# A change to a kernel

A Trainium2 kernel in raw Bass. Each change is traced through the code before it is run; then its result is given, and at the end why.

## The inputs

From the reference program:

~~~python
D_MODEL = 1024
BATCH = 1
SEQ = 256
DEPTH = 2
HEAD_DIM = 64
N_HEADS_DIFF = 4
N_HEADS_DIL = 6
N_HEADS_MOBA = 6
N_HEADS_MIX = N_HEADS_DIFF + N_HEADS_DIL + N_HEADS_MOBA
MIX_WIDTH = N_HEADS_MIX * HEAD_DIM
DIFF_HALF = HEAD_DIM // 2
ROPE_THETA = 500000.0
ROPE_FRACTION = 4
DILATED_PAIRS = ((128, 1), (512, 4), (2048, 16))
MOBA_BLOCK = 256
MOBA_TOPK = 3
MOBA_Q_CHUNK = 64
Q_BLOCK = 128
MEM_LEN = 256
N_HEADS_MEM = 4
MEM_WIDTH = N_HEADS_MEM * HEAD_DIM
D_FF = -(-(8 * D_MODEL) // (3 * 256)) * 256
EPS = 1e-6
kernel_name = "hymba_style_diff_dilated_moba_hybrid"
_drawn_inputs = setup_inputs
def setup_inputs(seed: int = 0) -> dict:
    key = jax.random.key(seed)
    ks = iter(jax.random.split(key, 40))
    def nrm(shape, scale):
        return jax.random.normal(next(ks), shape, dtype=jnp.float32) * scale
    def gain(shape):
        return 1.0 + nrm(shape, 0.02)
    L = DEPTH
    return {
        "x": nrm((BATCH, SEQ, D_MODEL), 1.0),
        "mem": nrm((BATCH, MEM_LEN, D_MODEL), 1.0),
        "positions": jnp.broadcast_to(jnp.arange(SEQ, dtype=jnp.int32)[None, :], (BATCH, SEQ)),
        "norm_mix": gain((L, D_MODEL)),
        "w_in": nrm((L, D_MODEL, 3 * MIX_WIDTH), D_MODEL ** -0.5),
        "qn_diff": gain((L, DIFF_HALF)),
        "kn_diff": gain((L, DIFF_HALF)),
        "lambda_q1": nrm((L, DIFF_HALF), 0.1),
        "lambda_k1": nrm((L, DIFF_HALF), 0.1),
        "lambda_q2": nrm((L, DIFF_HALF), 0.1),
        "lambda_k2": nrm((L, DIFF_HALF), 0.1),
        "subln_diff": gain((L, HEAD_DIM)),
        "qn_dil": gain((L, HEAD_DIM)),
        "kn_dil": gain((L, HEAD_DIM)),
        "qn_moba": gain((L, HEAD_DIM)),
        "kn_moba": gain((L, HEAD_DIM)),
        "w_out": nrm((L, MIX_WIDTH, D_MODEL), MIX_WIDTH ** -0.5),
        "norm_cross": gain((L, D_MODEL)),
        "norm_mem": gain((L, D_MODEL)),
        "w_mq": nrm((L, D_MODEL, MEM_WIDTH), D_MODEL ** -0.5),
        "w_mkv": nrm((L, D_MODEL, 2 * MEM_WIDTH), D_MODEL ** -0.5),
        "qn_mem": gain((L, HEAD_DIM)),
        "kn_mem": gain((L, HEAD_DIM)),
        "w_mo": nrm((L, MEM_WIDTH, D_MODEL), MEM_WIDTH ** -0.5),
        "norm_ffn": gain((L, D_MODEL)),
        "w_gate_up": nrm((L, D_MODEL, 2 * D_FF), D_MODEL ** -0.5),
        "w_down": nrm((L, D_FF, D_MODEL), D_FF ** -0.5),
    }
def setup_inputs(seed=0):
    import zlib
    import numpy as np
    out = dict(_drawn_inputs(seed))
    spreads = {}
    factors = {'norm_mix': 2.747,
     'qn_diff': 6.413,
     'kn_diff': 6.077,
     'lambda_q1': 8.0,
     'subln_diff': 4.376,
     'qn_dil': 8.0,
     'kn_dil': 8.0,
     'qn_moba': 8.0,
     'kn_moba': 8.0,
     'norm_cross': 8.0,
     'norm_mem': 8.0,
     'qn_mem': 8.0,
     'kn_mem': 8.0,
     'norm_ffn': 2.97}
    for name, (base, spread) in spreads.items():
        noise = np.random.default_rng([zlib.crc32(name.encode()), seed]).standard_normal(out[name].shape)
        drawn = base * np.exp(spread * noise) if base else spread * noise
        out[name] = __import__('jax').numpy.asarray(drawn.astype(out[name].dtype))
    for name, factor in factors.items():
        out[name] = (out[name] * factor).astype(out[name].dtype)
    return out
~~~

## The kernel

This version passes the check below. Parts that the changes do not touch are left out, as marked.

~~~python
import math
from contextlib import ExitStack
import numpy as np
import concourse.bass as bass
from concourse import mybir
P = 128
F32 = mybir.dt.float32
F32R = mybir.dt.float32r
I32 = mybir.dt.int32
ALU = mybir.AluOpType
ACT = mybir.ActivationFunctionType
AX_X = mybir.AxisListType.X
D = 1024
SEQ = 256
DEPTH = 2
# ... lines 16 to 20 left out
FF = 2816
EPS = 1e-6
THETA = 500000.0
T = SEQ // P
# ... lines 25 to 27 left out
FCH = FF // P
PAIRS = FCH // 2
RING = 3
U_QKV, U_MKV, U_OUT, U_MQ, U_MO, U_FFN = 0, 12, 14, 18, 20, 21
COLUMNS = (2, 0, 3, 1, 4, 5)
UNITS = U_FFN + 3 * PAIRS
FILLS = UNITS // RING
assert UNITS % RING == 0 and U_FFN % RING == 0
X_MIX, X_CROSS, X_FFN = range(3)
# ... lines 37 to 44 left out
ROT = (((2 * DIFF, 32, 4, 0, 0), (4, 64, 8, 4 * HD, 8)),
# ... lines 46 to 49 left out
        self.sem, self.per_layer = sem, per_layer
    def at(self, layer, k):
        return layer * self.per_layer + k
def trunk(nc, x, mem, positions, w, gains, consts, out):
    with ExitStack() as ctx:
        def sb(name, shape, dt=F32):
            return ctx.enter_context(nc.sbuf_tensor(name, shape, dt))
        def signal(name, per_layer=1):
            return Signal(ctx.enter_context(nc.semaphore(name)), per_layer)
        raw = [sb(f"raw{s}", [P, 2048]) for s in range(RING)]
        whi = [sb(f"whi{s}", [P, 2048], F32R) for s in range(RING)]
        wlo = [sb(f"wlo{s}", [P, 2048], F32R) for s in range(RING)]
        xs = sb("xs", [P, T, D])
        mem_sb = sb("mem_sb", [P, T, D])
        both = sb("both", [P, 2, KC, SEQ], F32R)
# ... lines 65 to 82 left out
        ahi = [sb(f"ahi{b}", [P, SEQ], F32R) for b in range(2)]
        alo = [sb(f"alo{b}", [P, SEQ], F32R) for b in range(2)]
# ... lines 85 to 87 left out
        small_gu = [qkv[:, 0, 1536 + 512 * b:2048 + 512 * b].rearrange("p (j n) -> p j n", j=2) for b in range(2)]
        gu = [qkv[:, 1, 512 + 512 * b:1024 + 512 * b].rearrange("p (j n) -> p j n", j=2) for b in range(2)]
# ... lines 90 to 123 left out
        rs = sb("rs", [P, 2, T])
# ... lines 125 to 136 left out
        ps = ctx.enter_context(nc.psum_tensor("ps", [P, 8, 512], F32))
# ... lines 138 to 161 left out
        s_out = signal("stored")
# ... lines 163 to 166 left out
        hi_done = [signal(f"hi_done{s}", FILLS) for s in range(RING)]
        lo_done = [signal(f"lo_done{s}", FILLS) for s in range(RING)]
        used = [signal(f"used{s}", FILLS) for s in range(RING)]
        summed = signal("summed", len(SUMS))
        x_new = signal("x_new", 3 * T * 2)
# ... lines 172 to 206 left out
        kmT_ps, kmT_out = signal("kmT_ps", 1), signal("kmT_out", 1)
        qmT_ps, qmT_out = signal("qmT_ps", T), signal("qmT_out", T)
        m_scores, m_max, m_probs = (signal(n, 4) for n in ("m_scores", "m_max", "m_probs"))
        m_pT_act, m_pT_dve = signal("m_pT_act", 1), signal("m_pT_dve", 3)
# ... lines 211 to 218 stand in the diff
        act_hi = signal("act_hi", FCH)
        act_lo = signal("act_lo", FCH)
        down_even = signal("down_even", PAIRS)
        root_in = signal("root_in")
# ... lines 223 to 227 left out
        def rotary(part, rot, scratch):
# ... lines 229 to 235 left out
            lo, hi = slice(0, half), slice(half, 2 * half)
            return v, cos, sin, m, lo, hi
        def heads_of_half(part, half):
            return qkv[:, :, part * D + 512 * half:part * D + 512 * half + 512]
        def dmas_before_ffn(s, upto=U_FFN):
            return sum(1 for u in range(upto) if u % RING == s)
        per_layer_dmas = [dmas_before_ffn(s) + PAIRS * (2 if s < 2 else 1) for s in range(RING)]
        def raw_level(layer, u, pair=0):
            s = u % RING
            if u < U_FFN:
# ... lines 246 to 249 left out
        def fill(u, pair=0):
            return u // RING + pair
        def used_before(layer, u, pair=0):
            return used[u % RING].at(layer, fill(u, pair))
        def used_after(layer, u, pair=0):
            return used[u % RING].at(layer, fill(u, pair) + 1)
        def row_gains(layer, u):
            if not U_MKV <= u < U_OUT:
                return [(slice(0, 2048 if u // 2 != U_MQ // 2 else 4 * MEM_W), None)]
            return [(slice(512 * k, 512 * k + 512), g_rows[:, layer, G_MEM, 4 * (u - U_MKV) + k:4 * (u - U_MKV) + k + 1])
# ... lines 260 to 270 left out
        def gu_banks(b, j):
            return ps[:, 2 * b:2 * b + 2, 256 * j:256 * j + 256]
        block = ctx.enter_context(nc.Block())
        @block.sync
        def _(sp):
            x_in = x.rearrange("b (t p) d -> p (b t) d", p=P)
            sp.dma_start(ident, consts["ident"]).then_inc(s_ident.sem, 16)
            sp.dma_start(xs[:, 0, :], x_in[:, 0, :]).then_inc(s_x[0].sem, 16)
            def load(layer, u, src, pair=0):
                s = u % RING
                if layer or u >= RING:
                    sp.wait_ge(hi_done[s].sem, hi_done[s].at(layer, fill(u, pair)))
                    sp.wait_ge(lo_done[s].sem, lo_done[s].at(layer, fill(u, pair)))
                for dst, part in src:
                    sp.dma_start(dst, part).then_inc(raw_in[s].sem, 16)
            def view(u, k):
                return raw[u % RING][:].rearrange("p (k n) -> p k n", k=k)
            for layer in range(DEPTH):
# ... lines 289 to 295 left out
                for i, c in enumerate(COLUMNS):
                    for h in range(2):
                        u = U_QKV + 2 * i + h
                        if layer == u == 0:
                            for k in range(4):
                                sp.dma_start(view(0, 4)[:, k, :], w_in[:, k, 512 * c:512 * c + 512]).then_inc(s_first[k].sem, 16)
                            sp.dma_start(xs[:, 1, :], x_in[:, 1, :]).then_inc(s_x[1].sem, 16)
                            continue
# ... lines 304 to 310 left out
                for h in range(2):
                    u = U_MQ + h
                    load(layer, u, [(raw[u % RING][:, 0:1024].rearrange("p (k n) -> p k n", k=4),
                                     w_mq[:, 4 * h:4 * h + 4, :])])
                load(layer, U_MO, [(view(U_MO, 2), w_mo)])
                with sp.Fori(0, PAIRS) as i:
                    for b in range(2):
                        u = U_FFN + b
                        dst = raw[u % RING][:].rearrange("p (k j n) -> p k j n", k=KC, j=2)
                        load(layer, u, [(dst[:, :, j, :], w_gu[:, :, j, bass.ds(i * 256 + b * 128, 128)])
                                        for j in range(2)], i)
# ... lines 322 to 333 stand in the diff
            with nc.allow_non_contiguous_dma(reason="256 positions"):
                pool.dma_start(pos_i[:], positions.rearrange("b (t p) -> p (b t)", p=P)).then_inc(s_pos.sem, 16)
            pool.dma_start(g_rot[:].rearrange("p l e n -> p (l e n)"),
                           gains["rot"].to_broadcast((P, DEPTH * 2 * NROT))).then_inc(s_rot.sem, 16)
            pool.dma_start(g_col[:].rearrange("p l e n -> p (l e n)"), consts["g_col"]).then_inc(s_rot.sem, 16)
# ... lines 339 to 343 left out
            def angles():
# ... lines 345 to 352 left out
                for i, quarter in ((0, 0.25), (1, 0.0)):
                    ins = pool.tensor_scalar(turns[:, i], ang[:, i], 1.0 / (2.0 * math.pi), quarter, ALU.mult, ALU.add)
                link(ins)
                link(pool.tensor_scalar(turns, turns, magic, None, ALU.add))
                link(pool.tensor_scalar(turns, turns, -magic, None, ALU.add))
                flat = ang.rearrange("p i t f -> p (i t f)")
                for n, part in enumerate(TWO_PI):
# ... lines 360 to 362 left out
                for n in range(len(TWO_PI)):
                    link(pool.tensor_tensor(flat, flat, two_pi[n], ALU.add))
                link(pool.tensor_scalar(ang[:, 0], ang[:, 0], math.pi / 2, None, ALU.add))
                pool.tensor_scalar(ang, ang, 3.1415925, -3.1415925, ALU.min, ALU.max).then_inc(s_cs.sem, 1)
            angles()
            def split_lo(layer, u, n=2048):
                s = u % RING
                pool.wait_ge(hi_done[s].sem, hi_done[s].at(layer, fill(u) + 1))
                pool.tensor_tensor(wlo[s][:, 0:n], raw[s][:, 0:n], whi[s][:, 0:n].bitcast(F32), ALU.subtract)\
                    .then_inc(lo_done[s].sem, 1)
# ... lines 373 to 384 left out
            for layer in range(DEPTH):
# ... lines 386 to 398 left out
                def rope_q(half):
                    for n in range(2):
# ... lines 401 to 405 left out
                        v, cos, sin, m, lo, hi = rotary(0, ROT[half][kind], rope)
# ... lines 407 to 433 left out
                if layer + 1 < DEPTH:
                    pool.wait_ge(x_new.sem, x_new.at(layer, 8 + 1))
                    split_lo(layer + 1, 1)
        @block.scalar
        def _(act):
            act.dma_start(g_rows[:].rearrange("p l g k -> p (l g k)"), consts["g_rows"]).then_inc(s_rows.sem, 16)
            act.dma_start(freqs[:], consts["freqs"]).then_inc(s_freq.sem, 16)
            def split_hi(layer, u, pair=0):
                s = u % RING
                if layer == 0 and u == 0:
                    for k in (2, 3):
                        cols = slice(512 * k, 512 * k + 512)
                        act.wait_ge(s_first[k].sem, 16)
                        ins = act.activation(whi[s][:, cols], raw[s][:, cols], ACT.Copy)
                        ins.then_inc((first_hi if k < 3 else hi_done[s]).sem, 1)
                    return
                act.wait_ge(raw_in[s].sem, raw_level(layer, u, pair))
                if layer or u >= RING:
                    act.wait_ge(used[s].sem, used_before(layer, u, pair))
                if layer == 0 and u == 1:
                    for k in range(4):
                        cols = slice(512 * k, 512 * k + 512)
                        ins = act.activation(whi[s][:, cols], raw[s][:, cols], ACT.Copy)
                        ins.then_inc((second_hi if k < 3 else hi_done[s]).sem, 1)
# ... lines 458 to 463 left out
                ins.then_inc(hi_done[s].sem, 1)
            def x_hi(layer, b, q):
# ... lines 466 to 468 left out
                for k in range(4):
                    c, tok, gain = chunk_of_x(layer, b, q, k)
                    ins = act.activation(thi[:, c, tok], ps[:, X_BANKS[b][q], k * P:(k + 1) * P], ACT.Copy, scale=gain)
                ins.then_inc(t_hi.sem, 1)
            def mem_hi(q):
                act.wait_ge(m_ps.sem, q + 1)
                act.activation(quarter(mhi, q), bank_as_chunks(MEM_BANKS[q]), ACT.Copy).then_inc(m_hi.sem, 1)
            def squares_of_x(layer, n, t):
                if layer == 0 and n == 0:
                    act.wait_ge(s_x[t].sem, 16)
                else:
                    act.wait_ge(x_new.sem, x_level(layer, n, 2 * t + 1))
# ... lines 481 to 484 left out
            for layer in range(DEPTH):
# ... lines 486 to 492 left out
                if layer == 0:
                    act.dma_start(table[:], consts["table"]).then_inc(s_table.sem, 16)
                    act.dma_start(small[:].rearrange("p l n -> p (l n)"),
                                  gains["small"].to_broadcast((P, DEPTH * N_SMALL))).then_inc(s_small.sem, 16)
# ... lines 497 to 500 left out
                def chunk_out(i, t):
                    if t == 0:
                        act.wait_ge(tile_done.sem, tile_done.at(layer, i + 1))
                    else:
                        act.wait_ge(used[(2 * i + 1) % RING].sem, used_after(layer, 2 * i + 1))
# ... lines 506 to 508 left out
                    act.activation(qkv[:, t, 512 * c:512 * c + 512], ps[:, proj_bank(i, t), :], ACT.Copy,
                                   scale=rs[:, 0, t:t + 1]).then_inc(proj_out.sem, 1)
# ... lines 511 to 537 left out
                def probT_out(m):
# ... lines 539 to 541 left out
                    act.activation(probT[m % 3], ps[:, 2, 0:384], ACT.Copy).then_inc(pT_out.sem, 1)
# ... lines 543 to 548 left out
                def heads_hi(e):
# ... lines 550 to 553 left out
                    act.activation(hhi[:, H_CHUNKS[e]:H_CHUNKS[e] + 2, :].rearrange("p k n -> p (k n)"), ps[:, H_BANKS[e], :],
                                   ACT.Copy).then_inc(h_hi.sem, 1)
                def mkv_tile(t):
                    if t == 0:
                        act.wait_ge(tile_done.sem, tile_done.at(layer, NCHUNK + 1))
                    else:
                        act.wait_ge(used[(U_MKV + 1) % RING].sem, used_after(layer, U_MKV + 1))
# ... lines 561 to 620 left out
                def query_out(t):
                    if t == 0:
                        act.wait_ge(mq_sum.sem, mq_sum.at(layer, 1))
                    else:
                        act.wait_ge(used[(U_MQ + 1) % RING].sem, used_after(layer, U_MQ + 1))
                    act.activation(qm[:, t, :], ps[:, QM_BANKS[t], 0:MEM_W], ACT.Copy).then_inc(mq_out.sem, 1)
                def queryT_out(t):
                    act.wait_ge(qmT_ps.sem, qmT_ps.at(layer, t + 1))
                    act.activation(qmT[:, :, t * P:(t + 1) * P], ps[:, MEM_T_BANKS[t], 0:SEQ].rearrange("p (j n) -> p j n", j=2),
                                   ACT.Copy).then_inc(qmT_out.sem, 1)
# ... lines 631 to 647 left out
                act.activation(m_probT[0], ps[:, M_PT_BANKS[0], :], ACT.Copy).then_inc(m_pT_act.sem, 1)
# ... lines 649 to 652 left out
                def heads_of_memory_hi(t):
                    act.wait_ge(omT_ps.sem, omT_ps.at(layer, t + 1))
                    act.activation(thi[:, 4:6, t * P:(t + 1) * P],
                                   ps[:, MEM_T_BANKS[t], SEQ:2 * SEQ].rearrange("p (j n) -> p j n", j=2), ACT.Copy)\
                        .then_inc(om_hi.sem, 1)
                heads_of_memory_hi(0)
                split_hi(layer, U_FFN)
                split_hi(layer, U_FFN + 1)
# ... lines 661 to 665 left out
                split_hi(layer, U_FFN + 2)
                def small_step(pair, b):
                    act.wait_ge(used[(U_FFN + b) % RING].sem, used_after(layer, U_FFN + b, pair))
                    if not_first(pair):
                        act.wait_ge(gu_done.sem, gu_done.at(layer, pair * 2 + b - 1))
                    act.activation(small_gu[b], gu_banks(b, 1), ACT.Copy).then_inc(small_out.sem, 1)
# ... lines 672 to 676 left out
                small_step(0, 0)
                silu_step(0, 0)
                split_hi(layer, U_FFN, 1)
                small_step(0, 1)
                silu_step(0, 1)
                split_hi(layer, U_FFN + 1, 1)
                with act.Fori(1, PAIRS - 1) as i:
                    small_step(i, 0)
                    silu_step(i, 0)
                    split_hi(layer, U_FFN + 2, i)
                    split_hi(layer, U_FFN, i + 1)
                    small_step(i, 1)
                    silu_step(i, 1)
                    split_hi(layer, U_FFN + 1, i + 1)
                small_step(PAIRS - 1, 0)
                silu_step(PAIRS - 1, 0)
# ... lines 693 to 700 stand in the diff
        def _(dve):
            links = [0]
            def link(ins):
                links[0] += 1
                ins.then_inc(dve_chain.sem, 1)
                dve.wait_ge(dve_chain.sem, links[0])
            def split_lo(layer, u, pair=0):
                s = u % RING
                dve.wait_ge(hi_done[s].sem, hi_done[s].at(layer, fill(u, pair) + 1))
                for cols, gain in row_gains(layer, u):
                    hi = whi[s][:, cols].bitcast(F32)
                    if gain is None:
                        ins = dve.tensor_tensor(wlo[s][:, cols], raw[s][:, cols], hi, ALU.subtract)
                    else:
                        ins = dve.scalar_tensor_tensor(wlo[s][:, cols], raw[s][:, cols], gain, hi, ALU.mult, ALU.subtract)
                ins.then_inc(lo_done[s].sem, 1)
            def rsqrt(n):
                v, h, y, t = (a[:, 0:n] for a in (nv, nh, ny, nt))
                dve.tensor_scalar(h, v, -0.5, None, ALU.mult)
                link(dve.tensor_scalar(y.bitcast(I32), v.bitcast(I32), -0.5, 1597463007.0, ALU.mult, ALU.add))
                for _ in range(3):
                    link(dve.tensor_tensor(t, y, h, ALU.mult))
                    link(dve.tensor_tensor(t, t, y, ALU.mult))
                    link(dve.scalar_tensor_tensor(y, t, 1.5, y, ALU.add, ALU.mult))
            def minus_rsqrt(n, out):
                v, h, y, t = (a[:, 0:n] for a in (nv, nh, ny, nt))
                dve.tensor_scalar(h, v, 0.5, None, ALU.mult)
                link(dve.tensor_scalar(y.bitcast(I32), v.bitcast(I32), -0.5, 1597463007.0, ALU.mult, ALU.add))
                for step in range(3):
                    link(dve.tensor_tensor(t, y, h, ALU.mult))
                    link(dve.tensor_tensor(t, t, y, ALU.mult))
                    if step < 2:
                        link(dve.scalar_tensor_tensor(y, t, -1.5, y, ALU.add, ALU.mult))
                    else:
                        link(dve.scalar_tensor_tensor(out, t.rearrange("p (t g) -> p t g", t=T), -1.5,
                                                      y.rearrange("p (t g) -> p t g", t=T), ALU.add, ALU.mult))
            def mean_eps(dst, sums, width):
                link(dve.tensor_scalar(dst, sums, 1.0 / width, EPS, ALU.mult, ALU.add))
# ... lines 739 to 747 left out
            def take_roots_of_x(layer, n):
                take_root()
                dve.tensor_copy(rs[:, n, :], ny[:, 0:T]).then_inc(rs_ready.sem, 1)
            def x_lo(layer, b, q):
                dve.wait_ge(t_hi.sem, t_hi.at(layer, 4 * b + place_of_x(b, q) + 1))
                for k in range(4):
                    c, tok, gain = chunk_of_x(layer, b, q, k)
                    ins = dve.scalar_tensor_tensor(tlo[:, c, tok], ps[:, X_BANKS[b][q], k * P:(k + 1) * P], gain,
                                                   thi[:, c, tok].bitcast(F32), ALU.mult, ALU.subtract)
                ins.then_inc(t_lo.sem, 1)
            def mem_lo_part(q):
                dve.wait_ge(m_hi.sem, q + 1)
                dve.tensor_tensor(quarter(mlo, q), bank_as_chunks(MEM_BANKS[q]), quarter(mhi, q).bitcast(F32),
                                  ALU.subtract).then_inc(m_lo.sem, 1)
# ... lines 762 to 765 left out
            def add_to_x(layer, stage, t, bank, scale=None, columns=(0, 1)):
                for c in columns:
                    if (stage, t, c) in SUMS:
                        dve.wait_ge(summed.sem, summed.at(layer, SUMS.index((stage, t, c)) + 1))
                    else:
                        unit = ((U_OUT + 2 + c,), (U_MO,), (U_FFN + 2, PAIRS - 1))[stage]
                        dve.wait_ge(used[unit[0] % RING].sem, used_after(layer, *unit))
                    cols = slice(512 * c, 512 * c + 512)
                    if scale is None:
                        ins = dve.tensor_tensor(xs[:, t, cols], ps[:, bank(t, c), :], xs[:, t, cols], ALU.add)
                    else:
                        ins = dve.scalar_tensor_tensor(xs[:, t, cols], ps[:, bank(t, c), :], scale[:, t:t + 1],
                                                       xs[:, t, cols], ALU.mult, ALU.add)
                    ins.then_inc(x_new.sem, 1)
# ... lines 780 to 799 left out
            for layer in range(DEPTH):
                if layer == 0:
                    for k in range(2):
                        cols = slice(512 * k, 512 * k + 512)
                        dve.wait_ge(s_first[k].sem, 16)
                        dve.tensor_copy(whi[0][:, cols], raw[0][:, cols]).then_inc(first_hi_dve.sem, 1)
                    x_lo(layer, X_MIX, 0)
                    for k in range(4):
                        cols = slice(512 * k, 512 * k + 512)
# ... lines 809 to 812 left out
                        else:
                            dve.wait_ge(hi_done[0].sem, 1)
                        ins = dve.tensor_tensor(wlo[0][:, cols], raw[0][:, cols], whi[0][:, cols].bitcast(F32), ALU.subtract)
                    ins.then_inc(lo_done[0].sem, 1)
# ... lines 817 to 824 left out
                def reduce_squares(e):
# ... lines 826 to 828 left out
                    dve.tensor_reduce(g32[:, part, :, 0:512 // w], sqc[:].rearrange("p t (g w) -> p t g w", w=w), AX_X,
                                      ALU.add).then_inc(reduced.sem, 1)
# ... lines 831 to 876 left out
                def rope_k(half):
                    dve.wait_ge(s_tab.sem, s_tab.at(layer, 1))
                    dve.wait_ge(scaled.sem, scaled.at(layer, 2 * half + 1))
                    for i, rot in enumerate(ROT[half]):
                        v, cos, sin, m, lo, hi = rotary(1, rot, rope_dve)
# ... lines 882 to 932 left out
                def variance(squares, done):
                    dve.wait_ge(squares[0].sem, squares[0].at(layer, 1))
                    link(dve.tensor_reduce(h_sums[:], squares[1], AX_X, ALU.add))
                    dve.tensor_scalar(h_var[:], h_sums[:], 1.0 / HD, EPS, ALU.mult, ALU.add).then_inc(done.sem, 1)
# ... lines 937 to 951 left out
                def add_out0(c, t):
                    if t == 0:
                        dve.wait_ge(out0_done.sem, out0_done.at(layer, c + 1))
                    else:
                        dve.wait_ge(used[(U_OUT + c) % RING].sem, used_after(layer, U_OUT + c))
                    cols = slice(512 * c, 512 * c + 512)
# ... lines 958 to 1013 left out
                def squares_of_second_tile():
                    dve.wait_ge(x_new.sem, x_new.at(layer, 4))
# ... lines 1016 to 1049 left out
                def mem_lo(t):
                    dve.wait_ge(om_hi.sem, om_hi.at(layer, t + 1))
                    tok = slice(t * P, (t + 1) * P)
                    dve.tensor_tensor(tlo[:, 4:6, tok], ps[:, MEM_T_BANKS[t], SEQ:2 * SEQ].rearrange("p (j n) -> p j n", j=2),
                                      thi[:, 4:6, tok].bitcast(F32), ALU.subtract).then_inc(om_lo.sem, 1)
                add_out(0, (0, 1))
                for q in range(2):
                    x_lo(layer, X_CROSS, q)
                split_lo(layer, U_MQ)
                add_out(1, (0,))
                split_lo(layer, U_MQ + 1)
                x_lo(layer, X_CROSS, 2)
# ... lines 1062 to 1065 left out
                x_lo(layer, X_CROSS, 3)
# ... lines 1067 to 1083 left out
                for t in range(T):
                    add_to_x(layer, 1, t, lambda t, c: 2 * t + c)
                for q in FFN_ORDER:
                    x_lo(layer, X_FFN, q)
# ... lines 1088 to 1090 left out
                for t in range(T):
                    ins = dve.tensor_scalar(rs_diag[:, t * P:(t + 1) * P], ident, rs[:, 1, t:t + 1], None, ALU.mult)
                ins.then_inc(diag_ready.sem, 1)
                split_lo(layer, U_FFN + 2)
                dve.wait_ge(row_ps.sem, row_ps.at(layer, 1))
                dve.tensor_copy(rs_row, ps[:, 4, 0:SEQ]).then_inc(row_out.sem, 1)
                dve.wait_ge(row_out.sem, row_out.at(layer, 1))
# ... lines 1098 to 1110 stand in the diff
                    if not_first(pair):
                        if b == 0:
                            dve.wait_ge(down_even.sem, down_even.at(layer, pair))
                        else:
                            dve.wait_ge(used[(U_FFN + 2) % RING].sem, used_after(layer, U_FFN + 2, pair - 1))
                    dve.tensor_copy(ahi[b][:], act_f[b]).then_inc(act_hi.sem, 1)
                    dve.wait_ge(act_hi.sem, act_hi.at(layer, f + 1))
                    dve.tensor_tensor(alo[b][:], act_f[b], ahi[b][:].bitcast(F32), ALU.subtract)\
# ... lines 1119 to 1121 left out
                split_lo(layer, U_FFN, 1)
                gate_step(0, 1)
                glu_step(0, 1)
                split_lo(layer, U_FFN + 1, 1)
                with dve.Fori(1, PAIRS - 1) as i:
                    gate_step(i, 0)
                    glu_step(i, 0)
                    split_lo(layer, U_FFN + 2, i)
                    split_lo(layer, U_FFN, i + 1)
                    gate_step(i, 1)
                    glu_step(i, 1)
                    split_lo(layer, U_FFN + 1, i + 1)
                gate_step(PAIRS - 1, 0)
                glu_step(PAIRS - 1, 0)
# ... lines 1136 to 1148 stand in the diff
                t, h = divmod(q, 2)
                if layer == 0 and b == X_MIX:
                    pe.wait_ge(s_x[t].sem, 16)
                else:
                    pe.wait_ge(x_new.sem, x_level(layer, b, q))
                for k in range(4):
                    ins = pe.transpose(ps[:, X_BANKS[b][q], k * P:(k + 1) * P],
                                       xs[:, t, (4 * h + k) * P:(4 * h + k + 1) * P], ident)
                ins.then_inc(t_ps.sem, 1)
            def products(layer, u, tiles, acc, chunks=4, k0=0, first=False, last=False, built=None, done=True, cols=512):
                s = u % RING
                pe.wait_ge(hi_done[s].sem, hi_done[s].at(layer, fill(u) + 1))
                n = min(cols, 512)
                if built is not None:
                    pe.wait_ge(built[0].sem, built[0].at(layer, built[2]))
                parts = [(thi, whi), (tlo, whi), (thi, wlo)]
                for part, (x_part, w_part) in enumerate(parts):
                    if x_part is tlo and built is not None:
                        pe.wait_ge(built[1].sem, built[1].at(layer, built[2]))
                    if w_part is wlo:
                        pe.wait_ge(lo_done[s].sem, lo_done[s].at(layer, fill(u) + 1))
                    for k in range(chunks):
                        for t in tiles:
                            for c in range(cols // n):
                                a = k * cols + c * n
                                ins = pe.matmul(acc(t, c), x_part[:, k0 + k, t * P:(t + 1) * P], w_part[s][:, a:a + n],
                                                start=first and k == 0 and part == 0,
                                                stop=last and k == chunks - 1 and part == 2)
                if done:
                    ins.then_inc(used[s].sem, 1)
                return ins
            def warm_up(n, bank=7):
                for _ in range(n):
                    pe.matmul(ps[:, bank, 0:P], ones[:], ones[:], start=True, stop=True)
            pe.wait_ge(s_ones.sem, 1)
# ... lines 1184 to 1190 stand in the diff
                def piece(u, t, part, acc, k0, first, last, sources=(thi, tlo), split=None):
                    s = u % RING
                    hi, lo = sources
                    if layer == 0 and u < 2:
                        x_part, w_part = ((hi, whi), (lo, whi), (hi, wlo))[part]
                    else:
                        x_part, w_part = ((hi, whi), (hi, wlo), (lo, whi))[part]
                    first_piece = layer == u == t == part == 0
                    second = layer == t == part == 0 and u == 1
                    if part == 0 and not first_piece and not second:
                        pe.wait_ge(hi_done[s].sem, hi_done[s].at(layer, fill(u) + 1))
                    if w_part is wlo:
                        pe.wait_ge(lo_done[s].sem, lo_done[s].at(layer, fill(u) + 1))
                    if split is not None:
                        if part == 0:
                            pe.wait_ge(split[0].sem, split[0].at(layer, split[2]))
                        if x_part is lo:
                            pe.wait_ge(split[1].sem, split[1].at(layer, split[2]))
                    for k in range(4):
# ... lines 1210 to 1217 left out
                        elif first_piece or second:
                            pe.wait_ge(hi_done[s].sem, 1)
                        ins = pe.matmul(ps[:, acc, :], x_part[:, k0 + k, t * P:(t + 1) * P],
                                        w_part[s][:, 512 * k:512 * k + 512],
                                        start=first and k == 0 and part == 0, stop=last and k == 3 and part == 2)
                    if t == 1 and part == 2:
                        ins.then_inc(used[s].sem, 1)
                    return ins
                def proj_piece(i, h, t, part):
                    if h == part == 0 and T * i + t >= 3:
                        pe.wait_ge(proj_out.sem, proj_out.at(layer, T * i + t - 2))
                    ins = piece(2 * i + h, t, part, proj_bank(i, t), 4 * h, h == 0, h == 1,
                                split=(t_hi, t_lo, 4 * X_MIX + 2 * t + h + 1) if i == 0 else None)
# ... lines 1231 to 1260 left out
                def out1_half(c, t, part, half):
# ... lines 1262 to 1264 left out
                    if half == part == 0:
                        pe.wait_ge(hi_done[s].sem, hi_done[s].at(layer, fill(U_OUT + 2 + c) + 1))
# ... lines 1267 to 1274 left out
                    if w_part is wlo:
                        pe.wait_ge(lo_done[s].sem, lo_done[s].at(layer, fill(U_OUT + 2 + c) + 1))
# ... lines 1277 to 1279 left out
                    if t == 1 and part == 2 and half == 1:
                        ins.then_inc(used[s].sem, 1)
# ... lines 1282 to 1431 left out
                def query(t, h):
# ... lines 1433 to 1435 left out
                    if t == 1:
                        ins.then_inc(used[(U_MQ + h) % RING].sem, 1)
# ... lines 1438 to 1470 left out
                def output(t, columns, parts):
                    s = U_MO % RING
                    final = (1, 2)[t]
                    if t == 0:
                        pe.wait_ge(hi_done[s].sem, hi_done[s].at(layer, fill(U_MO) + 1))
                    pe.wait_ge(om_hi.sem, om_hi.at(layer, t + 1))
                    tok = slice(t * P, (t + 1) * P)
                    for c in columns:
                        for part in parts:
                            x_part, w_part = ((thi, whi), (thi, wlo), (tlo, whi))[part]
                            if t == c == 0 and part == 1:
                                pe.wait_ge(lo_done[s].sem, lo_done[s].at(layer, fill(U_MO) + 1))
# ... lines 1483 to 1492 left out
                        else:
                            ins.then_inc(used[s].sem, 1)
# ... lines 1495 to 1506 left out
                build_x(layer, X_CROSS, 3)
# ... lines 1508 to 1529 left out
                build_x(layer, X_FFN, 0)
                output(1, (1,), (0,))
                build_x(layer, X_FFN, 2)
                build_x(layer, X_FFN, 1)
                output(1, (1,), (1, 2))
                def gate_up(pair, b):
                    s = (U_FFN + b) % RING
                    pe.wait_ge(hi_done[s].sem, hi_done[s].at(layer, fill(U_FFN + b, pair) + 1))
                    if not_first(pair):
                        pe.wait_ge(gu_done.sem, gu_done.at(layer, pair * 2 + b - 1))
                        for j in range(2):
                            bank = 2 * b + j
                            for k in range(KC):
                                a = (2 * k + j) * P
                                pe.matmul(ps[:, bank, :], whi[s][:, a:a + P], both[:, :, k, :], start=(k == 0), stop=False)
                            if j == 0:
                                pe.wait_ge(lo_done[s].sem, lo_done[s].at(layer, fill(U_FFN + b, pair) + 1))
                            for k in range(KC):
# ... lines 1548 to 1553 stand in the diff
                    steps = ((0, halves[0]), (1, halves[0]), (0, halves[1]), (1, halves[1]), (2, range(KC)))
                    for part, chunks in steps if b == 0 else ((part, range(KC)) for part in range(3)):
                        if part == 0 and b == 0:
                            pe.wait_ge(t_hi.sem, t_hi.at(layer, 4 * X_FFN + 2 + 2 * (chunks[0] > 0)))
                        if part == 1:
                            pe.wait_ge(lo_done[s].sem, lo_done[s].at(layer, fill(U_FFN + b, pair) + 1))
                        if part == 2 and b == 0:
                            pe.wait_ge(t_lo.sem, t_lo.at(layer, 4 * X_FFN + 4))
                        w_part, x_part = ((whi, thi), (wlo, thi), (whi, tlo))[part]
                        for j in range(2):
                            acc = ps[:, 2 * b + j, 0:256] if part < 2 else ps[:, 2 * b + j, 256:512]
                            for k in chunks:
                                a = (2 * k + j) * P
                                ins = pe.matmul(acc, w_part[s][:, a:a + P], x_part[:, k, :],
                                                start=(k == 0 and part != 1), stop=(k == KC - 1 and part > 0))
                        if b == part == 0 and chunks[0] == 0:
                            build_x(layer, X_FFN, 3)
                    ins.then_inc(used[s].sem, 1)
                def down(pair, b, first=False, last=False):
                    s = (U_FFN + 2) % RING
                    if b == 0:
                        pe.wait_ge(lo_done[s].sem, lo_done[s].at(layer, fill(U_FFN + 2, pair) + 1))
                    pe.wait_ge(act_lo.sem, act_lo.at(layer, pair * 2 + b + 1))
                    for t in range(T):
                        for c in range(2):
# ... lines 1579 to 1584 stand in the diff
                            if last and (2, t, c) in SUMS:
                                ins.then_inc(summed.sem, 1)
                    ins.then_inc((down_even.sem, used[s].sem)[b], 1)
                gate_up(0, 0)
                pe.wait_ge(diag_ready.sem, diag_ready.at(layer, 1))
# ... lines 1590 to 1600 stand in the diff
WARM = (8, 3)
QK_CHUNKS = (0, 1, 2, 3)
CHAIN_AT = (14, 26, 45, 53)
QKT_AT = (30, 43, 58, 72)
S_AT = (45, 47, 55, 61, 67, 70, 73, 78, 83, 86)
T_AT = (54, 57, 64, 69, 71, 72, 76, 77, 79, 80, 84, 85, 87, 90, 91, 92)
# ... lines 1607 to 1612 stand in the diff
HB_AT = (79, 81, 91)
KM_AT = 92
N_BUILD = 1
N_AT = (69, 70, 72, 74, 76, 78, 81, 82, 85, 86, 89, 90)
# ... lines 1617 to 1620 left out
X_BANKS = {X_MIX: (0, 1, 2, 3), X_CROSS: (0, 1, 2, 3), X_FFN: (6, 7, 4, 5)}
# ... lines 1622 to 1634 left out
def pv_place(m):
    return (3, (m % 8) * HD) if m < 12 else (0, (m - 12) * HD)
def proj_bank(i, t):
    return PROJ_BANKS[(T * i + t) % 3]
N_SMALL = 3 * HD + 4 * 32
# ... lines 1640 to 1645 stand in the diff
    parts, left = [], 2.0 * math.pi
    for bits in (5, 13, 21):
        c = math.floor(left * 2.0 ** bits) / 2.0 ** bits
        parts.append(c)
        left -= c
    return parts + [left]
TWO_PI = split_two_pi()
def mask_table():
# ... lines 1654 to 1659 left out
    for kind, c in enumerate(count):
# ... lines 1661 to 1670 left out
def kernel(**inputs):
# ... lines 1672 to 1682 left out
    def unrotated(kind):
        cols = []
        for n, half in zip(kinds, (4, 8, 8)):
            a = np.array(inputs[f"{kind}_{n}"])
            a[:, 0:2 * half] = 1.0
            cols.append(np.tile(a, (1, P // a.shape[1])))
        return np.stack(cols, axis=2)
# ... lines 1690 to 1706 left out
~~~

## The check

Each version is built for the chip and then run in the instruction-level simulator with its race detector on. The run must end, and the outputs must be finite and agree with the reference within bounds. A version can fail by a data race, a semaphore race, a deadlock, NaN or inf, wrong values, a read of memory that it has not written, or a refusal by the build. The simulator fills memory that was never written with NaN and refuses most reads of bytes that still belong to an earlier tile.

## Change 1, to the kernel above

~~~diff
--- before.py
+++ after.py
@@ -211,8 +211,10 @@
         m_pT_ps, m_pv = (signal(n, 4) for n in ("m_pT_ps", "m_pv"))
         om_ready, omT_ps, om_hi, om_lo = (signal(n, T) for n in ("om_ready", "omT_ps", "om_hi", "om_lo"))
         diag_ready, row_ps, row_out = (signal(n, 1) for n in ("diag_ready", "row_ps", "row_out"))
-        small_out = signal("small_out", FCH)
-        gu_done = signal("gu_done", FCH)
+        gate_half = signal("gate_half")
+        tail_half = signal("tail_half")
+        small_out = signal("small_out", FCH + 1)
+        gu_done = signal("gu_done", FCH + 1)
         gate_done = signal("gate_done", FCH)
         silu_done = signal("silu_done", FCH)
         glu = signal("glu", FCH)
@@ -322,12 +324,10 @@
                     u = U_FFN + 2
                     load(layer, u, [(view(u, 2), w_down[:, bass.ds(i * 2, 2), :])], i)
             out_rows = out.rearrange("b (t p) d -> p (b t) d", p=P)
-            for t in range(T):
-                for c in range(2):
-                    cols = slice(512 * c, 512 * c + 512)
-                    sp.wait_ge(x_new.sem, x_new.at(DEPTH - 1, 8 + 2 * t + c + 1))
-                    sp.dma_start(out_rows[:, t, cols], xs[:, t, cols]).then_inc(s_out.sem, 16)
-            sp.wait_ge(s_out.sem, 16 * 2 * T)
+            for n, (t, a, b) in enumerate(STORES):
+                sp.wait_ge(x_new.sem, x_new.at(DEPTH - 1, 8 + n + 1))
+                sp.dma_start(out_rows[:, t, a:b], xs[:, t, a:b]).then_inc(s_out.sem, 16)
+            sp.wait_ge(s_out.sem, 16 * len(STORES))
         @block.gpsimd
         def _(pool):
             mem_rows = mem.rearrange("b (t p) d -> p (b t) d", p=P)
@@ -693,8 +693,16 @@
                 split_hi(layer, U_FFN + 2, PAIRS - 1)
                 if layer + 1 < DEPTH:
                     split_hi(layer + 1, 0)
-                small_step(PAIRS - 1, 1)
+                def small_half(j):
+                    if j == 0:
+                        act.wait_ge(gate_half.sem, gate_half.at(layer, 1))
+                        act.wait_ge(gu_done.sem, gu_done.at(layer, FCH - 2))
+                    else:
+                        act.wait_ge(used[(U_FFN + 1) % RING].sem, used_after(layer, U_FFN + 1, PAIRS - 1))
+                    act.activation(small_gu[1][:, j, :], ps[:, 2 + j, 256:512], ACT.Copy).then_inc(small_out.sem, 1)
+                small_half(0)
                 silu_step(PAIRS - 1, 1)
+                small_half(1)
                 if layer + 1 < DEPTH:
                     split_hi(layer + 1, 1)
         @block.vector
@@ -1098,13 +1106,22 @@
                 def gate_step(pair, b):
                     f = pair * 2 + b
                     dve.wait_ge(small_out.sem, small_out.at(layer, f + 1))
-                    dve.tensor_tensor(gu[b], gu_banks(b, 0), small_gu[b], ALU.add).then_inc(gu_done.sem, 1)
+                    if last_chunk(pair, b):
+                        dve.tensor_tensor(gu[1][:, 0, :], ps[:, 2, 0:256], small_gu[1][:, 0, :], ALU.add)\
+                           .then_inc(gu_done.sem, 1)
+                    else:
+                        dve.tensor_tensor(gu[b], gu_banks(b, 0), small_gu[b], ALU.add).then_inc(gu_done.sem, 1)
                     dve.wait_ge(gu_done.sem, gu_done.at(layer, f + 1))
                     if not_first(pair):
                         dve.wait_ge(silu_done.sem, silu_done.at(layer, pair * 2 + b - 1))
                     dve.tensor_tensor(gate_n[b], gu[b][:, 0, :], rs_row, ALU.mult).then_inc(gate_done.sem, 1)
                 def glu_step(pair, b):
                     f = pair * 2 + b
+                    if last_chunk(pair, b):
+                        dve.wait_ge(small_out.sem, small_out.at(layer, FCH + 1))
+                        dve.tensor_tensor(gu[1][:, 1, :], ps[:, 3, 0:256], small_gu[1][:, 1, :], ALU.add)\
+                           .then_inc(gu_done.sem, 1)
+                        dve.wait_ge(gu_done.sem, gu_done.at(layer, FCH + 1))
                     dve.wait_ge(silu_done.sem, silu_done.at(layer, f + 1))
                     dve.tensor_tensor(act_f[b], gu[b][:, 1, :], silu_g[b], ALU.mult).then_inc(glu.sem, 1)
                     dve.wait_ge(glu.sem, glu.at(layer, f + 1))
@@ -1136,13 +1153,29 @@
                 split_lo(layer, U_FFN + 2, PAIRS - 1)
                 gate_step(PAIRS - 1, 1)
                 glu_step(PAIRS - 1, 1)
+                def add_down(t):
+                    add_to_x(layer, 2, t, lambda t, c: 4 + 2 * c + t, rs[:, 1, :])
+                def split_next(a, b):
+                    dve.wait_ge(hi_done[0].sem, hi_done[0].at(layer + 1, 1))
+                    return dve.tensor_tensor(wlo[0][:, a:b], raw[0][:, a:b], whi[0][:, a:b].bitcast(F32), ALU.subtract)
                 if layer + 1 < DEPTH:
-                    split_lo(layer + 1, 0)
-                for t in range(T):
-                    add_to_x(layer, 2, t, lambda t, c: 4 + 2 * c + t, rs[:, 1, :])
-                    if layer + 1 < DEPTH and t == 0:
-                        for q in range(2):
-                            x_lo(layer + 1, X_MIX, q)
+                    split_next(0, 1024)
+                    add_down(0)
+                    split_next(1024, 2048).then_inc(lo_done[0].sem, 1)
+                    x_lo(layer + 1, X_MIX, 0)
+                    add_down(1)
+                    x_lo(layer + 1, X_MIX, 1)
+                else:
+                    add_down(0)
+                    add_to_x(layer, 2, 1, lambda t, c: 4 + 2 * c + t, rs[:, 1, :], columns=(0,))
+                    for n in range(2):
+                        cols = slice(512 + 256 * n, 768 + 256 * n)
+                        if n == 0:
+                            dve.wait_ge(tail_half.sem, 1)
+                        else:
+                            dve.wait_ge(used[(U_FFN + 2) % RING].sem, used_after(layer, U_FFN + 2, PAIRS - 1))
+                        dve.scalar_tensor_tensor(xs[:, 1, cols], ps[:, 7, 256 * n:256 * n + 256], rs[:, 1, 1:2],
+                                                 xs[:, 1, cols], ALU.mult, ALU.add).then_inc(x_new.sem, 1)
         @block.tensor
         def _(pe):
             def build_x(layer, b, q):
@@ -1184,7 +1217,7 @@
             warm_up(WARM[0])
             pe.wait_ge(s_ident.sem, 16)
             for layer in range(DEPTH):
-                for q in range(2):
+                for q in range(2) if layer == 0 else (1,):
                     build_x(layer, X_MIX, q)
                 if layer == 0:
                     warm_up(WARM[1])
@@ -1548,6 +1581,8 @@
                                 a = (2 * k + j) * P
                                 ins = pe.matmul(ps[:, bank, 0:256], wlo[s][:, a:a + P], thi[:, k, :], start=False,
                                                 stop=(k == KC - 1))
+                            if j == 0 and last_chunk(pair, b):
+                                ins.then_inc(gate_half.sem, 1)
                         ins.then_inc(used[s].sem, 1)
                         return
                     halves = (range(0, 4), range(4, KC))
@@ -1579,6 +1614,19 @@
                             a = b * D + c * 512
                             acc = ps[:, 4 + 2 * c + t, :]
                             tok = slice(t * P, (t + 1) * P)
+                            if last and t == c == 1:
+                                if layer + 1 < DEPTH:
+                                    build_x(layer + 1, X_MIX, 0)
+                                else:
+                                    for n in range(2):
+                                        part = ps[:, 7, 256 * n:256 * n + 256]
+                                        hi, lo = (m[s][:, a + 256 * n:a + 256 * n + 256] for m in (whi, wlo))
+                                        pe.matmul(part, ahi[b][:, tok], hi, start=False, stop=False)
+                                        pe.matmul(part, ahi[b][:, tok], lo, start=False, stop=False)
+                                        ins = pe.matmul(part, alo[b][:, tok], hi, start=False, stop=n == 1)
+                                        if n == 0:
+                                            ins.then_inc(tail_half.sem, 1)
+                                    continue
                             pe.matmul(acc, ahi[b][:, tok], whi[s][:, a:a + 512], start=first, stop=False)
                             pe.matmul(acc, ahi[b][:, tok], wlo[s][:, a:a + 512], start=False, stop=False)
                             ins = pe.matmul(acc, alo[b][:, tok], whi[s][:, a:a + 512], start=False, stop=last)
@@ -1590,11 +1638,15 @@
                 pe.matmul(ps[:, 4, 0:SEQ], ones[:], rs_diag, start=True, stop=True).then_inc(row_ps.sem, 1)
                 gate_up(0, 1)
                 down(0, 0, first=True)
-                with pe.Fori(1, PAIRS) as i:
+                with pe.Fori(1, PAIRS - 1) as i:
                     gate_up(i, 0)
                     down(i - 1, 1)
                     gate_up(i, 1)
                     down(i, 0)
+                gate_up(PAIRS - 1, 0)
+                down(PAIRS - 2, 1)
+                gate_up(PAIRS - 1, 1)
+                down(PAIRS - 1, 0)
                 down(PAIRS - 1, 1, last=True)
 FILLERS = 12 * (NCHUNK + 1) + 9
 OUT1_EARLY = ((0, 0), (1, 0), (0, 1))
@@ -1607,6 +1659,7 @@
 V_AT = (64, 69, 69, 71, 77, 77, 79, 79, 83, 83, 88, 88, 92, 92, 97, 97)
 V_CHUNKS = (4, 5)
 SUMS = [(0, 0, 0), (0, 0, 1), (1, 0, 0), (1, 0, 1), (1, 1, 0), (2, 0, 0), (2, 0, 1), (2, 1, 0)]
+STORES = ((0, 0, 512), (0, 512, 1024), (1, 0, 512), (1, 512, 768), (1, 768, 1024))
 SUB_AT = 76
 MEM_AT = (19, 20, 21, 22)
 MEM_SQ_AT = 22
@@ -1640,6 +1693,8 @@
 N_TABLE = 6 * P
 def not_first(pair):
     return not isinstance(pair, int) or pair > 0
+def last_chunk(pair, b):
+    return isinstance(pair, int) and pair == PAIRS - 1 and b == 1
 def lam_init(layer):
     return 0.8 - 0.6 * math.exp(-0.3 * layer)
 def split_two_pi():
~~~

### Trace

1. Hunks in order.
- Signals: new `gate_half` (per_layer 1) and `tail_half`; `small_out` and `gu_done` go from 22 to 23 per layer.
- SP: five stores from `STORES`, waiting on `x_new` and `s_out`.
- ACT: the last `small_step` becomes `small_half(0)` (bank 2) and `small_half(1)` (bank 3), around `silu_step`.
- DVE `gate_step`/`glu_step`: the last chunk's add is split into bank 2 and bank 3.
- DVE tail: `split_next` halves of `wlo[0]`, reordered `add_down` and `x_lo`; in the last layer, bank 7 is read in two halves.
- PE: `build_x(layer, X_MIX, q)` only for q = 1 when layer > 0.
- PE `gate_up`: `gate_half` incremented after j = 0 of the last chunk.
- PE `down`: early `build_x(layer + 1, X_MIX, 0)`, or bank 7 written in two halves with `tail_half`.
- PE loop: the last pair is peeled off. New `STORES` and `last_chunk`.

2. Constants. FCH = 22, PAIRS = 11, UNITS = 54, FILLS = 18. `last_chunk` holds only for pair 10, b = 1, f = 21. After peeling, `Fori(1, 10)` runs i = 1..9 and the four explicit calls repeat the body for i = 10, so the PE sequence is kept.

3. Do `small_out` and `gu_done` reach 23 per layer? Chunks f = 0..20 give 21 each. `small_half(0)` gives 22 and `small_half(1)` 23; `gate_step(10, 1)` waits `small_out.at(layer, 22)` and `glu_step` waits `at(layer, 23)`. The two DVE adds give `gu_done` 22 and 23. Layer 1 starts at 23 for both, which matches `FCH + 1`.

4. Bank 2 against bank 3 in the last `gate_up`. PE waits `gu_done.at(layer, 20)`, the add of f = 19 that last read banks 2 and 3. `gate_half` is attached to the last j = 0 matmul, and the Trainium skill, "TensorE: Matmul & The Clock Gate", states that matmuls start and end in program order, so bank 2 is complete. ACT reads `ps[:, 2, 256:512]` while PE writes bank 3, a different bank. ACT also waits `gu_done.at(layer, FCH - 2)` = 20, the same level the old `small_step` used for `small_gu[1]`. DVE reads `ps[:, 2, 0:256]` after `small_out` 22. For bank 3, ACT waits `used_after(layer, 22, 10)` = `used[1].at(layer, 18)`, raised by the last j = 1 matmul, and DVE reads after `small_out` 23. The three engines take each bank in turn.

5. Can ACT and DVE block each other here? ACT: `small_half(0)`, `silu_step(10, 1)`, `small_half(1)`. DVE: `gate_step` needs `small_out` 22 and raises `gate_done`; `glu_step` needs `small_out` 23 and `silu_done` 22. The body of `silu_step` is left out. `small_half(1)` itself waits only for PE's `gate_up(10, 1)`, whose waits are met by earlier work, and the printed waits form no cycle.

6. Reuse of banks 2 and 3 in layer 1. `gate_up(0, ·)` has no `gu_done` wait, but `down(10, 1)` waits `act_lo.at(layer, 22)`, which follows both DVE adds through the waits in `glu_step`. Later PE writes come after it.

7. The early `build_x(1, X_MIX, 0)`. It is issued in `down(10, 1, last=True)` of layer 0, after the groups (t, c) = (0,0), (0,1), (1,0), each of which raises `summed`. It waits `x_level(1, X_MIX, 0)`; that function is left out. The old DVE ran `x_lo(layer + 1, X_MIX, 0)` before the t = 1 adds, so the level is at most that of the t = 0 adds. Those need `summed` for (2,0,0) and (2,0,1), already issued. DVE first runs `split_next(0, 1024)`, needing `hi_done[0].at(1, 1)` = 19 from `split_hi(layer + 1, 0)`, which needs `used[0].at(1, 0)` = 18 from `gate_up(10, 0)`. All precede, so PE is released. The transposes write bank 0, last read by the add of f = 20, ordered through `act_lo`.

8. The reordered DVE tail in layer 0. `x_lo(1, X_MIX, 0)` needs `t_hi` for q = 0. `add_down(1)` needs `summed` (2,1,0) and `used[2].at(0, 18)`, raised after bank 7's group, which follows the transposes. `x_lo(1, X_MIX, 1)` needs `build_x` q = 1, issued next on PE. `lo_done[0]` is raised once, on the second half of `split_next`; `wlo[0]` was released through `used[0]` and `hi_done[0]`. The ACT order of `x_hi` and `squares_of_x` is left out.

9. Counts in the last layer. `x_new` rises to at(1, 9) and at(1, 10) for t = 0, at(1, 11) for (1, 0), then 12 and 13 for the halves. The stores wait at(1, 9) to at(1, 13), that is 21 to 25, with matching columns. 13 exceeds `3 * T * 2` = 12, but only in the last layer, and no layer-2 level is formed. `s_out` ends at 80. The `continue` skips the `summed` test, and (2,1,1) is not in `SUMS`, so no increment is lost; `ins` is the n = 1 matmul, which raises `used[2]`.

10. Accumulation in bank 7. `acc` for t = c = 1 is bank 4 + 2 + 1 = 7. The group was opened with `start=first` in `down(0, 0)` over all 512 columns. The halves use `start=False`, with weight columns a = 1024 + 512 = 1536 to 1792 and 1792 to 2048, inside the 2048 columns. The sums would be right.

11. Is the first half of bank 7 read while PE still writes the bank? For n = 0 PE issues three matmuls into `ps[:, 7, 0:256]` and the third carries `ins.then_inc(tail_half.sem, 1)`. Three matmuls into `ps[:, 7, 256:512]` follow with no wait. DVE runs `dve.wait_ge(tail_half.sem, 1)` and then `scalar_tensor_tensor` reading `ps[:, 7, 0:256]` on all 128 partitions. This read waits for neither `used[2]` nor anything else after the n = 1 matmuls, and those matmuls wait for no `x_new` level. The bytes are disjoint, but bank and quadrants are the same. The Trainium skill, "PSUM — Partial Sum Buffer", states that a TensorE write and a VectorE read on one bank and quadrant collide even at disjoint columns, and that PSUM is to be guarded by bank, not by address. The pair is unordered on every schedule. The hardware allows a read in the middle of an accumulation group when it is synchronised, which this one is not with respect to the second half.

12. Remaining places. The n = 1 read waits `used[2].at(1, 18)` and is safe. The store of `xs[:, 1, 512:768]` waits 24 and does not overlap the DVE write of columns 768 to 1024. Each DVE add has one PSUM input. `tail_half` has a single increment and `gate_half` one per layer, so no wait can be met by the wrong increment.

13. Weighing. Counts, cycles and accumulation flags close in steps 3 to 10. The one fault is step 11: the VectorE read of bank 7's low half against the TensorE writes to its high half in the last layer, unordered by any semaphore. The forecast is a failure by a PSUM bank conflict reported as a data race; a pass would require the detector to judge by bytes alone.

Verdict before the run: it fails with a data race (chance of passing: 17 in 100).

### Result

The version failed with a data race.

~~~text
PsumBankConflict: PSUM bank conflict (core 0): DVE READ(ps) and the earlier PE WRITE(ps) both use PSUM bank 7, partitions 0-31, and nothing orders them: the earlier instruction is PE instruction #3572 and engine DVE is only synchronized with PE instructions through #3569.
Prior Instruction I-5440 :  PE Matmult out=[dt.float32@ps_set+3840:[[4096, 128], [1, 256]]] in=[dt.float32r@whi2_set+1792:[[2048, 128], [1, 256]], dt.float32r@alo1_set+128:[[256, 128], [1, 128]]] start_tensor_calc=False stop_tensor_calc=True tile_size=(128, 128) tile_position=(0, 0)  update:S[used2]++1
Current Instruction I-2662 : DVE TensorScalarPtr wait:S[tail_half]>=1 out=[dt.float32@xs_set+1536:[[2048, 128], [1, 256]]] in=[dt.float32@ps_set+3584:[[4096, 128], [1, 256]], dt.float32@rs_set+3:[[4, 128], [1, 1]], dt.float32@xs_set+1536:[[2048, 128], [1, 256]]] op0=AluOpType.mult reverse0=False op1=AluOpType.add reverse1=False apply_transpose=False is_tensor_scalar_addr=False is_scalar_tensor_tensor=True is_tensor_tensor_scan=False negate_second_output=False  update:S[x_new]++1
~~~

## Trying a fix

Step 11 found it: the DVE read is the `tail_half` add, and PE #3572, raising `used2`, closes the high half of bank 7; DVE is synchronized only through #3569. The repair must finish bank 7 before `tail_half` and send what remains to released bank 0, keeping the overlap.

~~~diff
--- before.py
+++ after.py
@@ -1174,6 +1174,8 @@
                             dve.wait_ge(tail_half.sem, 1)
                         else:
+                            link(dve.scalar_tensor_tensor(xs[:, 1, cols], ps[:, 7, 256:512], rs[:, 1, 1:2],
+                                                          xs[:, 1, cols], ALU.mult, ALU.add))
                             dve.wait_ge(used[(U_FFN + 2) % RING].sem, used_after(layer, U_FFN + 2, PAIRS - 1))
-                        dve.scalar_tensor_tensor(xs[:, 1, cols], ps[:, 7, 256 * n:256 * n + 256], rs[:, 1, 1:2],
+                        dve.scalar_tensor_tensor(xs[:, 1, cols], ps[:, 7 if n == 0 else 0, 0:256], rs[:, 1, 1:2],
                                                  xs[:, 1, cols], ALU.mult, ALU.add).then_inc(x_new.sem, 1)
         @block.tensor
@@ -1619,12 +1621,11 @@
                                     build_x(layer + 1, X_MIX, 0)
                                 else:
-                                    for n in range(2):
-                                        part = ps[:, 7, 256 * n:256 * n + 256]
-                                        hi, lo = (m[s][:, a + 256 * n:a + 256 * n + 256] for m in (whi, wlo))
-                                        pe.matmul(part, ahi[b][:, tok], hi, start=False, stop=False)
-                                        pe.matmul(part, ahi[b][:, tok], lo, start=False, stop=False)
-                                        ins = pe.matmul(part, alo[b][:, tok], hi, start=False, stop=n == 1)
-                                        if n == 0:
-                                            ins.then_inc(tail_half.sem, 1)
+                                    low, rest = ps[:, 7, 0:256], ps[:, 0, 0:256]
+                                    pe.matmul(low, ahi[b][:, tok], wlo[s][:, a:a + 256], start=False, stop=False)
+                                    pe.matmul(low, alo[b][:, tok], whi[s][:, a:a + 256], start=False, stop=False)
+                                    pe.matmul(acc, ahi[b][:, tok], whi[s][:, a:a + 512], start=False, stop=True)\
+                                      .then_inc(tail_half.sem, 1)
+                                    pe.matmul(rest, ahi[b][:, tok], wlo[s][:, a + 256:a + 512], start=True, stop=False)
+                                    ins = pe.matmul(rest, alo[b][:, tok], whi[s][:, a + 256:a + 512], start=False, stop=True)
                                     continue
                             pe.matmul(acc, ahi[b][:, tok], whi[s][:, a:a + 512], start=first, stop=False)
~~~

`tail_half` now follows the last write to bank 7, whose final matmul covers all 512 columns. The two remaining products open bank 0, whose readers precede `act_lo` 22, and DVE reads them after `used[2]`. `link` orders the two updates of columns 768 to 1024; `x_new` still ends at 25. The risks are a left-out reader of bank 0, an odd use of `link`, or a later hidden fault, none of which is indicated by the printed waits. Chance of passing: 87 in 100.

The patched version passed the check.

The pass confirms the new order of writes and reads; no chip ran the patched version. The patch cures the fault: `tail_half` follows the last bank 7 matmul, and the other two products go to bank 0. The five stores and the early low-half add stay. Two half-width matmuls follow `tail_half` instead of three, and DVE makes one more linked add.

## Why change 1 failed

The deciding rule is that two engines on one bank and quadrant must be ordered whatever their addresses. The Trainium skill, "PSUM — Partial Sum Buffer", states it, and it settles that a chip is harmed too: such an overlap raises a collision error, and colliding reads mostly return wrong data. Before the change, (2, 1, 1) was not in `SUMS`, so `add_to_x` waited `used_after(layer, *unit)`, raised by the final matmul into that bank.

The trace in hindsight. The forecast of the trace was right, and step 11 decided it. The doubt in step 13 is settled: for two engines in PSUM the detector judges by bank and quadrant, not by bytes. Steps 5, 7 and 8 rested on left-out lines: the body of `silu_step`, `x_level`, and ACT's order of `x_hi` and `squares_of_x`; step 7 inferred its level from the old DVE order. The patched version keeps those changes and ends without deadlock in the simulator. It also completes the five stores of step 9, with `x_new` still ending at 25.

To carry over. When a matmul output is split so that part can be read early, compute the PSUM bank and quadrants of each part: each access by TensorE, VectorE or ScalarE must be ordered against every access by another of these engines to that bank and quadrant, reads and writes alike, even at disjoint columns. The `gate_half` split across banks 2 and 3 meets this; the change's split inside bank 7 did not, because no wait ordered the low-half read against the high-half matmuls.
